# Semaphore declarations regrouped, and the hi/lo split of the first half of the MLA output moved within the stick-breaking head loop

A Trainium2 kernel in raw Bass, reviewed for correctness before it was run.

## The reference

~~~python
import math
import jax, jax.numpy as jnp
from jax import lax
import numpy as np
D_MODEL = 1024
BATCH = 1
SEQ = 512
DEPTH = 1
MEM_LEN = 256
MLA_HEADS = 8
MLA_Q_RANK = 256
MLA_KV_RANK = 128
MLA_NOPE = 64
MLA_ROPE = 32
MLA_V = 64
ROPE_THETA = 10000.0
SB_HEADS = 8
SB_HEAD_DIM = 64
X_HEADS = 4
X_HEAD_DIM = 128
D_FF = -(-8 * D_MODEL // (3 * 256)) * 256
Q_BLOCK = 128
EPS = 1e-6
SB_WIDTH = SB_HEADS * SB_HEAD_DIM
IN_SPLITS = (MLA_Q_RANK, MLA_KV_RANK, MLA_ROPE, SB_WIDTH, SB_WIDTH, SB_WIDTH, D_MODEL, D_MODEL)
D_IN = MLA_Q_RANK + MLA_KV_RANK + MLA_ROPE + 3 * SB_WIDTH + 2 * D_MODEL
kernel_name = "hybrid_mla_stickbreaking_gated_block"
def rms_norm(x, g):
    xf = x.astype(jnp.float32)
    y = xf * lax.rsqrt(jnp.mean(xf * xf, axis=-1, keepdims=True) + EPS)
    return (y * g.astype(jnp.float32)).astype(x.dtype)
def rope_cos_sin(positions):
    inv_freq = ROPE_THETA ** (-jnp.arange(0, MLA_ROPE, 2, dtype=jnp.float32) / MLA_ROPE)
    ang = positions.astype(jnp.float32)[..., None] * inv_freq
    return jnp.cos(ang), jnp.sin(ang)
def apply_rope(x, cos, sin):
    half = x.shape[-1] // 2
    x1 = x[..., :half].astype(jnp.float32)
    x2 = x[..., half:].astype(jnp.float32)
    out = jnp.concatenate([x1 * cos - x2 * sin, x2 * cos + x1 * sin], axis=-1)
    return out.astype(x.dtype)
def mla_block(qb, blk, k, v):
    scale = 1.0 / math.sqrt(MLA_NOPE + MLA_ROPE)
    s = jnp.einsum('bqhd,bkhd->bhqk', qb, k).astype(jnp.float32) * scale
    q_pos = blk * Q_BLOCK + jnp.arange(Q_BLOCK)
    k_pos = jnp.arange(k.shape[1])
    mask = k_pos[None, :] <= q_pos[:, None]
    s = jnp.where(mask, s, jnp.finfo(jnp.float32).min)
    p = jax.nn.softmax(s, axis=-1).astype(v.dtype)
    return jnp.einsum('bhqk,bkhd->bqhd', p, v)
def stick_breaking_block(qb, blk, k, v):
    scale = 1.0 / math.sqrt(SB_HEAD_DIM)
    z = jnp.einsum('bqhd,bkhd->bhqk', qb, k).astype(jnp.float32) * scale
    q_pos = blk * Q_BLOCK + jnp.arange(Q_BLOCK)
    k_pos = jnp.arange(k.shape[1])
    mask = k_pos[None, :] < q_pos[:, None]
    log_beta = jax.nn.log_sigmoid(z)
    log_one_minus = jnp.where(mask, jax.nn.log_sigmoid(-z), 0.0)
    suffix = lax.cumsum(log_one_minus, axis=3, reverse=True) - log_one_minus
    a = jnp.where(mask, jnp.exp(log_beta + suffix), 0.0).astype(v.dtype)
    return jnp.einsum('bhqk,bkhd->bqhd', a, v)
def blocked_attend(block_fn, q, k, v):
    b, s, h, dq = q.shape
    dv = v.shape[-1]
    nb = s // Q_BLOCK
    qb = q.reshape(b, nb, Q_BLOCK, h, dq).transpose(1, 0, 2, 3, 4)
    out = lax.map(lambda a: block_fn(a[0], a[1], k, v), (qb, jnp.arange(nb)))
    return out.transpose(1, 0, 2, 3, 4).reshape(b, s, h * dv)
def setup_inputs(seed: int = 0) -> dict:
    key = jax.random.key(seed)
    ks = jax.random.split(key, 24)
    def w(k, shape, fan_in):
        return jax.random.normal(k, shape, jnp.float32) * (fan_in ** -0.5)
    def gain(k, shape):
        return 1.0 + 0.01 * jax.random.normal(k, shape, jnp.float32)
    L = DEPTH
    return {
        "x": jax.random.normal(ks[0], (BATCH, SEQ, D_MODEL), jnp.float32),
        "mem": jax.random.normal(ks[1], (BATCH, MEM_LEN, D_MODEL), jnp.float32),
        "positions": jnp.broadcast_to(jnp.arange(SEQ, dtype=jnp.int32)[None, :], (BATCH, SEQ)),
        "g_mix": gain(ks[2], (L, D_MODEL)),
        "w_in": w(ks[3], (L, D_MODEL, D_IN), D_MODEL),
        "b_gate": 0.01 * jax.random.normal(ks[4], (L, 2, D_MODEL), jnp.float32),
        "g_q_lat": gain(ks[5], (L, MLA_Q_RANK)),
        "w_uq": w(ks[6], (L, MLA_Q_RANK, MLA_HEADS * (MLA_NOPE + MLA_ROPE)), MLA_Q_RANK),
        "g_kv_lat": gain(ks[7], (L, MLA_KV_RANK)),
        "w_ukv": w(ks[8], (L, MLA_KV_RANK, MLA_HEADS * (MLA_NOPE + MLA_V)), MLA_KV_RANK),
        "w_a_proj": w(ks[9], (L, MLA_HEADS * MLA_V, D_MODEL), MLA_HEADS * MLA_V),
        "w_b_proj": w(ks[10], (L, SB_WIDTH, D_MODEL), SB_WIDTH),
        "w_o": w(ks[11], (L, D_MODEL, D_MODEL), D_MODEL),
        "g_x": gain(ks[12], (L, D_MODEL)),
        "g_mem": gain(ks[13], (L, D_MODEL)),
        "w_xq": w(ks[14], (L, D_MODEL, X_HEADS * X_HEAD_DIM), D_MODEL),
        "w_xkv": w(ks[15], (L, D_MODEL, 2 * X_HEADS * X_HEAD_DIM), D_MODEL),
        "w_xo": w(ks[16], (L, X_HEADS * X_HEAD_DIM, D_MODEL), X_HEADS * X_HEAD_DIM),
        "g_ffn": gain(ks[17], (L, D_MODEL)),
        "w_gate": w(ks[18], (L, D_MODEL, D_FF), D_MODEL),
        "w_up": w(ks[19], (L, D_MODEL, D_FF), D_MODEL),
        "w_down": w(ks[20], (L, D_FF, D_MODEL), D_FF),
        "g_final": gain(ks[21], (D_MODEL,)),
    }
def reference(x, mem, positions, g_mix, w_in, b_gate, g_q_lat, w_uq, g_kv_lat, w_ukv,
              w_a_proj, w_b_proj, w_o, g_x, g_mem, w_xq, w_xkv, w_xo,
              g_ffn, w_gate, w_up, w_down, g_final):
    b, s, _ = x.shape
    m_len = mem.shape[1]
    cos, sin = rope_cos_sin(positions)
    split_points = list(np.cumsum(IN_SPLITS)[:-1])
    for l in range(DEPTH):
        h = rms_norm(x, g_mix[l])
        proj = h @ w_in[l]
        c_q, c_kv, k_r, sb_q, sb_k, sb_v, gate_a, gate_b = jnp.split(proj, split_points, axis=-1)
        q = (rms_norm(c_q, g_q_lat[l]) @ w_uq[l]).reshape(b, s, MLA_HEADS, MLA_NOPE + MLA_ROPE)
        q_rope = apply_rope(q[..., MLA_NOPE:], cos[:, :, None, :], sin[:, :, None, :])
        q_a = jnp.concatenate([q[..., :MLA_NOPE], q_rope], axis=-1)
        kv = (rms_norm(c_kv, g_kv_lat[l]) @ w_ukv[l]).reshape(b, s, MLA_HEADS, MLA_NOPE + MLA_V)
        k_r = apply_rope(k_r, cos, sin)
        k_a = jnp.concatenate(
            [kv[..., :MLA_NOPE], jnp.broadcast_to(k_r[:, :, None, :], (b, s, MLA_HEADS, MLA_ROPE))], axis=-1)
        v_a = kv[..., MLA_NOPE:]
        o_a = blocked_attend(mla_block, q_a, k_a, v_a)
        o_b = blocked_attend(
            stick_breaking_block,
            sb_q.reshape(b, s, SB_HEADS, SB_HEAD_DIM),
            sb_k.reshape(b, s, SB_HEADS, SB_HEAD_DIM),
            sb_v.reshape(b, s, SB_HEADS, SB_HEAD_DIM))
        merged = (jax.nn.sigmoid(gate_a + b_gate[l, 0]) * (o_a @ w_a_proj[l])
                  + jax.nn.sigmoid(gate_b + b_gate[l, 1]) * (o_b @ w_b_proj[l]))
        x = x + merged @ w_o[l]
        hx = rms_norm(x, g_x[l])
        mn = rms_norm(mem, g_mem[l])
        xq = (hx @ w_xq[l]).reshape(b, s, X_HEADS, X_HEAD_DIM)
        xkv = (mn @ w_xkv[l]).reshape(b, m_len, 2, X_HEADS, X_HEAD_DIM)
        xs = jnp.einsum('bqhd,bkhd->bhqk', xq, xkv[:, :, 0]).astype(jnp.float32) / math.sqrt(X_HEAD_DIM)
        xp = jax.nn.softmax(xs, axis=-1).astype(x.dtype)
        xo = jnp.einsum('bhqk,bkhd->bqhd', xp, xkv[:, :, 1]).reshape(b, s, X_HEADS * X_HEAD_DIM)
        x = x + xo @ w_xo[l]
        hf = rms_norm(x, g_ffn[l])
        x = x + (jax.nn.silu(hf @ w_gate[l]) * (hf @ w_up[l])) @ w_down[l]
    return rms_norm(x, g_final)
_drawn_inputs = setup_inputs
def setup_inputs(seed=0):
    import zlib
    import numpy as np
    out = dict(_drawn_inputs(seed))
    spreads = {}
    factors = {'g_mix': 8.0,
     'b_gate': 8.0,
     'g_q_lat': 8.0,
     'g_kv_lat': 8.0,
     'g_x': 8.0,
     'g_mem': 8.0,
     'g_ffn': 8.0,
     'g_final': 5.482}
    for name, (base, spread) in spreads.items():
        noise = np.random.default_rng([zlib.crc32(name.encode()), seed]).standard_normal(out[name].shape)
        drawn = base * np.exp(spread * noise) if base else spread * noise
        out[name] = __import__('jax').numpy.asarray(drawn.astype(out[name].dtype))
    for name, factor in factors.items():
        out[name] = (out[name] * factor).astype(out[name].dtype)
    return out
~~~

## The kernel before

This version passed the check below.

Parts that the change does not touch are left out, as marked.

~~~python
from contextlib import ExitStack
import concourse.bass as bass
import numpy as np
from concourse import mybir
from concourse.alu_op_type import AluOpType as ALU
F32 = mybir.dt.float32
F32R = mybir.dt.float32r
I32 = mybir.dt.int32
ACT = mybir.ActivationFunctionType
AX_X = mybir.AxisListType.X
P = 128
S = 512
D = 1024
KD = D // P
MEM = 256
NH = 8
NOPE, ROPE, DV = 64, 32, 64
QK = NOPE + ROPE
QR, KVR = 256, 128
SBH, SBD = 8, 64
XH, XD = 4, 128
FF = 2816
KF = FF // P
EPS = 1e-6
MLA_SCALE = QK ** -0.5
SB_SCALE = SBD ** -0.5
X_SCALE = XD ** -0.5
NEG = -1.0e30
HALF_PI = float(np.pi / 2)
KB = 1024
NT = S // P
C_CQ, C_CKV, C_KR = 0, QR, QR + KVR
C_SBQ = C_KR + ROPE
C_SBK = C_SBQ + SBH * SBD
C_SBV = C_SBK + SBH * SBD
C_GA = C_SBV + SBH * SBD
U_CQ, U_SB, U_GATE, U_MERGE, U_WO, U_XV, U_XKQ, U_XO, U_FFN, U_DOWN, U_END = (
    0, 4, 16, 32, 40, 48, 52, 60, 64, 108, 132)
G_CQ, G_SB, G_GATE, G_MERGE, G_WO, G_XKQ, G_XO, G_FFN, G_DOWN, G_END = (
    0, 4, 16, 32, 48, 56, 64, 72, 116, 124)
SB_FIRST = 3
SB_FILL = (2, 1, 1, 1, 1, 1, 1, 1)
# ... lines 43 to 45 left out
OFF = (0, 512, 896, 1152)
CAUSAL = 1408
PT_STEP = 384
DOWN_K = (8, 8, 6)
R_MIX, R_X, R_MEM, R_FFN, R_FINAL, R_BIAS, R_Q, R_KV, R_ALL = 0, 8, 16, 24, 32, 40, 56, 58, 59
def build(nc, x, mem, positions, g_mix, w_in, b_gate, g_q_lat, w_uq, g_kv_lat, w_ukv, w_a_proj,
          w_b_proj, w_o, g_x, g_mem, w_xq, w_xkv, w_xo, g_ffn, w_gate, w_up, w_down, g_final,
          signed_freq, out):
    with ExitStack() as ctx:
# ... lines 55 to 59 left out
        def sem(name):
            return ctx.enter_context(nc.semaphore(name))
# ... lines 62 to 144 left out
        mem_junk = area("mem_junk", [P, D], F32, 24)
        mn_hi = area("mn_hi", [P, KD, MEM], F32R, 0)
        mn_lo = area("mn_lo", [P, KD, MEM], F32R, 8)
        xk_hi = area("xk_hi", [P, 4, MEM], F32R, 24)
        xk_lo = area("xk_lo", [P, 4, MEM], F32R, 28)
        xv_hi = area("xv_hi", [P, 2, S], F32R, 56)
        xv_lo = area("xv_lo", [P, 2, S], F32R, 60)
        xq_hi = area("xq_hi", [P, 4, S], F32R, 64)
        xq_lo = area("xq_lo", [P, 4, S], F32R, 72)
        xq_raw = [area(f"xq_raw{b}", [P, S], F32, 80 + 2 * b) for b in range(2)]
        xp = [area(f"xp{b}", [P, 4, MEM], F32, (84, 115)[b]) for b in range(2)]
        xpT_hi = area("xpT_hi", [P, 2, S], F32R, 16)
        xpT_lo = area("xpT_lo", [P, 2, S], F32R, 20)
        late_hi = [area(f"late_hi{n}", [P, 1024], F32R, 8 * n) for n in range(2)]
        late_lo = [area(f"late_lo{n}", [P, 1024], F32R, 4 + 8 * n) for n in range(2)]
        xo_hi = area("xo_hi", [P, 4, S], F32R, 91)
        xo_lo = area("xo_lo", [P, 4, S], F32R, 99)
        f_hi = area("f_hi", [P, KF, S], F32R, 0)
        f_lo = area("f_lo", [P, KF, S], F32R, 44)
        end_hi = sb("end_hi", [P, 1024], F32R, 0)
        end_lo = sb("end_lo", [P, 1024], F32R, 16 * KB)
        g_t = [area(f"g_t{b}", [P, S], F32, 107 + 2 * b) for b in range(2)]
        u_t = [area(f"u_t{b}", [P, S], F32, 111 + 2 * b) for b in range(2)]
        yT = area("yT", [P, 4, S], F32, 88)
        y_nat = area("y_nat", [P, NT, D], F32, 104)
        ps = [ctx.enter_context(nc.psum_tensor(f"ps{b}", [P, S], F32)) for b in range(8)]
        raw_in = [sem(f"raw_in{s}") for s in range(2)]
        hi_done = sem("hi_done")
        lo_done = sem("lo_done")
        unit_done = sem("unit_done")
        evac = sem("evac")
        more_in = [sem(f"more_in{n}") for n in range(2)]
        x_in = [sem(f"x_in{q}") for q in range(4)]
        gain_mix_in, gains_in, pos_in, wu_in, mem_in, y_out = map(sem, ("gain_mix_in", "gains_in", "pos_in", "wu_in", "mem_in", "y_out"))
        pool_const = sem("pool_const")
        const_r = sem("const_r")
        gains_T, gains_ok = sem("gains_T"), sem("gains_ok")
        x_T = sem("x_T")
        x_kept = sem("x_kept")
        h_hi_ok, h_lo_ok = sem("h_hi_ok"), sem("h_lo_ok")
        sq_ok, sq_added = sem("sq_ok"), sem("sq_added")
        sum_clear = sem("sum_clear")
        stat_ok, rs_ok = sem("stat_ok"), sem("rs_ok")
        ln_ok, sq_kv_ok = sem("ln_ok"), sem("sq_kv_ok")
        freq_in = sem("freq_in")
        trig_arg, trig_ok = sem("trig_arg"), sem("trig_ok")
        dve_step, act_step, pool_step = sem("dve_step"), sem("act_step"), sem("pool_step")
        wu_hi_ok, wu_lo_ok = sem("wu_hi_ok"), sem("wu_lo_ok")
        cn_ok, c_hi_ok, c_lo_ok = sem("cn_ok"), sem("c_hi_ok"), sem("c_lo_ok")
        kr_ok, kr_hi_ok, kr_lo_ok = sem("kr_ok"), sem("kr_hi_ok"), sem("kr_lo_ok")
        va_mm, va_hi_ok, va_lo_ok = sem("va_mm"), sem("va_hi_ok"), sem("va_lo_ok")
        proj_mm = sem("proj_mm")
        dve_rope = sem("dve_rope")
        rope_ok, qk_hi_ok, qk_lo_ok, rope_lo_ok = map(sem, ("rope_ok", "qk_hi_ok", "qk_lo_ok", "rope_lo_ok"))
        s_mm, s_ok, e_ok, r_ok, p_ok = map(sem, ("s_mm", "s_ok", "e_ok", "r_ok", "p_ok"))
        t_mm, pt_hi_ok, pt_lo_ok = sem("t_mm"), sem("pt_hi_ok"), sem("pt_lo_ok")
        pv_mm, o_ok = sem("pv_mm"), sem("o_ok")
        pt_zero_ok, sp_zero_ok = sem("pt_zero_ok"), sem("sp_zero_ok")
        vT_mm, vb_hi_ok, vb_lo_ok = sem("vT_mm"), sem("vb_hi_ok"), sem("vb_lo_ok")
        qk_b_hi_ok, qk_b_lo_ok = sem("qk_b_hi_ok"), sem("qk_b_lo_ok")
        z_mm, z_ok, l_ok, sp_ok, sp_hi_ok, sp_lo_ok = map(sem, ("z_mm", "z_ok", "l_ok", "sp_ok", "sp_hi_ok", "sp_lo_ok"))
        w_mm, a_ok, a_hi_ok, a_lo_ok = sem("w_mm"), sem("a_ok"), sem("a_hi_ok"), sem("a_lo_ok")
        pvb_mm, ob_hi_ok, ob_ok = sem("pvb_mm"), sem("ob_hi_ok"), sem("ob_ok")
        sig_ok, oa_hi_ok, oa_lo_ok = sem("sig_ok"), sem("oa_hi_ok"), sem("oa_lo_ok")
        m_ok, m_hi_ok, m_lo_ok = sem("m_ok"), sem("m_hi_ok"), sem("m_lo_ok")
        mem_sq, mem_rs = sem("mem_sq"), sem("mem_rs")
        mem_n, mem_T, mn_hi_ok, mn_lo_ok = sem("mem_n"), sem("mem_T"), sem("mn_hi_ok"), sem("mn_lo_ok")
        xv_hi_ok, xv_lo_ok, xk_hi_ok = sem("xv_hi_ok"), sem("xv_lo_ok"), sem("xk_hi_ok")
        xo_mm = sem("xo_mm")
        xq_hi_ok, xq_lo_ok = sem("xq_hi_ok"), sem("xq_lo_ok")
        xs_mm, xs_max, xe_ok, xp_ok = sem("xs_mm"), sem("xs_max"), sem("xe_ok"), sem("xp_ok")
        xt_mm, xt_hi_ok, xt_lo_ok = sem("xt_mm"), sem("xt_hi_ok"), sem("xt_lo_ok")
        xpv_mm, xo_hi_ok, xo_lo_ok = sem("xpv_mm"), sem("xo_hi_ok"), sem("xo_lo_ok")
        silu_ok, f_ok, f_hi_ok, f_lo_ok = sem("silu_ok"), sem("f_ok"), sem("f_hi_ok"), sem("f_lo_ok")
        y_ok, yT_mm, y_rs, y_left, y_right = map(sem, ("y_ok", "yT_mm", "y_rs", "y_left", "y_right"))
        end_mm, end_ok = sem("end_mm"), sem("end_ok")
        def fl(ap):
            return ap.bitcast(F32)
        def tile(t, m, n=1):
            return t[:, m:m + n, :] if isinstance(m, int) else t[:, bass.ds(m, n), :]
        def col(t, m):
            return t[:, m:m + 1] if isinstance(m, int) else t[:, bass.ds(m, 1)]
        def bank(b, n=1, w=S):
            return ps[b][:, 0:w].rearrange("p (a n) -> p a n", a=n)
        def cols(base, m, w=P):
            return base[:, :, m:m + w] if isinstance(m, int) else base[:, :, bass.ds(m, w)]
        def repeat(eng, first, n, body):
            with eng.Fori(first, first + n) as i:
                body(i)
        class Steps:
            def __init__(self, eng, s):
                self.eng, self.sem, self.n = eng, s, 0
            def link(self, ins):
                ins.then_inc(self.sem, 1)
                self.n += 1
                self.eng.wait_ge(self.sem, self.n)
        w_in_v = w_in[0].rearrange("(k p) n -> p k n", p=P)
        fills, u = [], U_SB + SB_FIRST
        for n in SB_FILL:
            fills.append(list(range(u, u + n)))
            u += n
        S_BANK, S_COL = (2, 2, 3, 7), (0, 256, 0, 0)
        P_AT = (0, 128, 384, 768)
        T_BANK, T_COL = (4, 4, 5, 6), (0, 128, 0, 0)
        VA_BANK, V_BANK = (2, 3, 6, 7), (1, 7)
        FIRST_HI = (1, 3, 4)
        BEHIND = (0, 2, 4, 5)
        XO_BANK = (0, 1, 7, 3, 2, 4, 5, 6)
        END_BANKS = (1, 6)
        DONE = (1, 1, 2, 3)
        block = ctx.enter_context(nc.Block())
        @block.sync
        def _(sp):
            def load3(u, s, src, k, free=None):
                sp.wait_ge(lo_done, u - 1 if free is None else free)
                w = src.shape[2]
                sp.dma_start(raw[s][:, 0:k * w].rearrange("p (k n) -> p k n", k=k), src).then_inc(raw_in[s], 16)
            for n, (c, w) in enumerate(((C_CQ, P), (C_CQ + P, P), (C_CKV, P), (C_KR - NOPE, QK))):
                if n == 2:
                    sp.wait_ge(x_in[-1], 16)
                dst = (raw + raw_more)[n][:, 0:KD * w].rearrange("p (k n) -> p k n", k=KD)
                sp.dma_start(dst, cols(w_in_v, c, w)).then_inc((raw_in + more_in)[n], 16)
                if n == 0:
                    sp.dma_start(gain_rows[0:8, :], g_mix[0].rearrange("(k p) -> k p", p=P)).then_inc(gain_mix_in, 16)
            rows = ((g_x[0], R_X, 8), (g_mem[0], R_MEM, 8), (g_ffn[0], R_FFN, 8), (g_final, R_FINAL, 8),
                    (b_gate[0].rearrange("a n -> (a n)"), R_BIAS, 16), (g_q_lat[0], R_Q, 2), (g_kv_lat[0], R_KV, 1))
            for src, row, count in rows:
                sp.dma_start(gain_rows[row:row + count, :], src.rearrange("(k p) -> k p", p=P)).then_inc(gains_in, 16)
            sp.dma_start(wu_raw[:, 0:1536].rearrange("p (k n) -> p k n", k=2),
                         w_uq[0].rearrange("(k p) n -> p k n", p=P)).then_inc(wu_in, 16)
            sp.dma_start(wu_raw[:, 1536:2560], w_ukv[0]).then_inc(wu_in, 16)
            for s in range(2):
                load3(U_SB + s, s, cols(w_in_v, C_SBQ + P * s), KD, free=s + 1)
# ... lines 278 to 320 left out
            for t in range(NT):
                sp.wait_ge(y_left, t + 1)
                sp.wait_ge(y_right, t + 1)
                sp.dma_start(out[0, t * P:(t + 1) * P, :], y_nat[:, t, :]).then_inc(y_out, 16)
            sp.wait_ge(y_out, 16 * NT)
# ... lines 326 to 713 left out
        def _(act):
# ... lines 715 to 773 left out
            for n, size, b in ((0, QR, 7), (1, KVR, 6)):
                act.wait_ge(stat_ok, N_CQ + n + 1)
                act.activation(rs_c[n][:, :], ps[b][:, :], ACT.Ln, scale=1.0 / size, bias=eps_c).then_inc(ln_ok, 1)
            exp_and_ln()
            for n in range(2):
                act.wait_ge(ln_ok, N_CQ + n + 1)
                act.activation(rs_c[n][:, :], rs_c[n][:, :], ACT.Exp, scale=-0.5).then_inc(rs_ok, 1)
            act.wait_ge(kr_ok, 1)
            act.wait_ge(unit_done, 4)
# ... lines 783 to 792 left out
            def stage_hi(h):
                b = h % 2
                act.wait_ge(proj_mm, 2 * h + 1)
                if h >= 2:
                    act.wait_ge(s_mm, 3 * (h - 1))
                act.activation(q_hi[b][0:NOPE, :], ps[4][0:NOPE, :], ACT.Copy).then_inc(qk_hi_ok, 1)
                act.wait_ge(proj_mm, 2 * h + 2)
                act.activation(k_hi[b][0:NOPE, :], ps[5][0:NOPE, :], ACT.Copy).then_inc(qk_hi_ok, 1)
            def stage_rope_hi(h):
                act.wait_ge(rope_ok, h + 1)
                act.activation(q_hi[h % 2][r, :], roped[r, :], ACT.Copy).then_inc(qk_hi_ok, 1)
            def mla_out(h):
                act.wait_ge(pv_mm, h + 1)
                rows = slice(h % 2 * DV, (h % 2 + 1) * DV)
                act.activation(oa[rows, h // 2, :], ps[6][rows, :], ACT.Copy).then_inc(o_ok, 1)
            def sb_stage_hi(h):
                rows = slice(h % 2 * SBD, (h % 2 + 1) * SBD)
                if h >= 2:
                    act.wait_ge(z_mm, 4 * (h - 1))
                act.activation(k_st[h % 2][rows, :], sbk[rows, h // 2, :], ACT.Copy).then_inc(qk_b_hi_ok, 1)
                act.activation(qq_hi[h % 2][rows, :], sbq[rows, h // 2, :], ACT.Copy).then_inc(qk_b_hi_ok, 1)
# ... lines 814 to 816 left out
            for h in range(NH):
                for i in range(NT):
                    p = probs[:, P_AT[i]:P_AT[i] + (i + 1) * P]
                    act.wait_ge(s_ok, 4 * h + i + 1)
                    act.activation(p, p, ACT.Exp, bias=stat[:, i:i + 1], scale=-1.0,
                                   accum_out=stat[:, 8 + i:9 + i]).then_inc(e_ok, 1)
                if h + 1 < NH:
                    stage_hi(h + 1)
                else:
                    sb_stage_hi(0)
                act.wait_ge(r_ok, h + 1)
                act.wait_ge(e_ok, 4 * h + 4)
                for i in range(NT):
                    p = probs[:, P_AT[i]:P_AT[i] + (i + 1) * P]
                    act.activation(p, p, ACT.Copy, scale=stat[:, 12 + i:13 + i]).then_inc(p_ok, 1)
                if h >= 1:
                    mla_out(h - 1)
# ... lines 834 to 843 left out
            def softplus(h):
                for n, j in enumerate((3, 2, 1, 0)):
                    st = stick[:, S_AT[j]:S_AT[j] + S - j * P]
                    act.wait_ge(z_ok, 4 * h + n + 1)
                    if h >= 1:
                        act.wait_ge(a_lo_ok, 4 * (h - 1) + n + 1)
                    d0 = j * P - Q0[j]
                    steps.link(act.activation(st, ps[5 - j][:, d0:d0 + S - j * P], ACT.Abs))
                    steps.link(act.activation(st, st, ACT.Exp, scale=-1.0))
                    act.activation(st, st, ACT.Ln, bias=one_c).then_inc(l_ok, 1)
            def softplus_hi(h):
                for n, j in enumerate((3, 2, 1, 0)):
                    w = S - j * P
                    act.wait_ge(sp_ok, 4 * h + n + 1)
                    if h >= 1 and n == 0:
                        act.wait_ge(w_mm, 4 * h)
                    d = OFF[j] + j * P - Q0[j]
                    act.activation(sp_hi[:, d:d + w], stick[:, S_AT[j]:S_AT[j] + w], ACT.Copy).then_inc(sp_hi_ok, 1)
            def v_hi(tiles):
                for t in tiles:
                    act.wait_ge(vT_mm, t + 1)
                    act.activation(vb_hi[:, t, :], ps[V_BANK[t % 2]][:, :], ACT.Copy).then_inc(vb_hi_ok, 1)
            S_AT = (0, 512, 896, 1152)
            softplus(0)
            v_hi((0, 1))
            softplus_hi(0)
            split_hi(U_GATE + 1, 1)
            mla_out(NH - 1)
            v_hi((2, 3))
            def sb_out(h):
                act.wait_ge(pvb_mm, h + 1)
                rows = slice(h % 2 * SBD, (h % 2 + 1) * SBD)
                act.activation(ob_hi[rows, h // 2, :], ps[6][rows, :], ACT.Copy).then_inc(ob_hi_ok, 1)
            for h in range(SBH):
                if h >= 1:
                    softplus(h)
                    softplus_hi(h)
                if h >= 1:
                    u = U_GATE + 2 * h
                    split_hi(u + 1, (u + 1) % 2)
                    sb_out(h - 1)
                if h + 1 < SBH:
                    sb_stage_hi(h + 1)
                if h >= SBH - 2:
                    act.wait_ge(qk_b_lo_ok, 4 * (4 if h == SBH - 2 else SBH))
                    t = 2 * (h - SBH + 2)
                    act.activation(oa_hi[:, t:t + 2, :], oa[:, t:t + 2, :], ACT.Copy).then_inc(oa_hi_ok, 1)
                for n, j in enumerate((3, 2, 1, 0)):
                    w = S - j * P
                    act.wait_ge(w_mm, 4 * h + n + 1)
                    act.wait_ge(sp_lo_ok, 4 * h + n + 1)
                    d0 = j * P - Q0[j]
                    act.activation(stick[:, S_AT[j]:S_AT[j] + w], ps[5 - j][:, d0:d0 + w], ACT.Exp).then_inc(a_ok, 1)
                for n, j in enumerate((3, 2, 1, 0)):
                    w = S - j * P
                    act.wait_ge(a_ok, 4 * h + n + 1)
                    if h >= 1 and n == 0:
                        act.wait_ge(pvb_mm, h)
                    d = OFF[j] + j * P - Q0[j]
                    act.activation(a_hi[:, d:d + w], stick[:, S_AT[j]:S_AT[j] + w], ACT.Copy).then_inc(a_hi_ok, 1)
                u = U_GATE + 2 * h + 1
                split_hi(u + 1, (u + 1) % 2)
            split_hi(U_MERGE + 1, 1)
            act.preload_act_table_set("sigmoid_and_others")
            sb_out(SBH - 1)
            act.wait_ge(evac, G_MERGE)
            def merge(t):
                for part in range(2):
                    for b in range(2):
                        g = tile(gates, 8 * part + 2 * t + b)
                        act.activation(g, g, ACT.Sigmoid, bias=col(gains, R_BIAS + 8 * part + 2 * t + b)).then_inc(sig_ok, 1)
                    split_hi(U_MERGE + 2 * t + 2 + part, part)
                for b in range(2):
                    act.wait_ge(m_ok, 2 * t + b + 1)
                    act.activation(tile(m_hi, 2 * t + b), tile(gates, 2 * t + b), ACT.Copy).then_inc(m_hi_ok, 1)
            repeat(act, 0, 4, merge)
            act.preload_act_table_set("natural_log")
            act.wait_ge(mem_sq, 2)
            steps.link(act.activation(stat_x[:, 4:6], stat_x[:, 4:6], ACT.Ln, scale=1.0 / D, bias=eps_c))
            exp_and_ln()
            act.activation(stat_x[:, 4:6], stat_x[:, 4:6], ACT.Exp, scale=-0.5).then_inc(mem_rs, 1)
            def wo(i):
                for s in range(2):
                    m = 2 * i + s
                    split_hi(U_WO + m + 2, s)
                    act.wait_ge(evac, G_WO + m + 1)
                    square(Q_X2 + m, tile(xT, m))
                    gained(h_hi, m, tile(xT, m), R_X, h_hi_ok)
            wo(0)
            for m in range(KD):
                act.wait_ge(mem_T, m // 2 + 1)
                act.activation(mn_hi[:, m, :], ps[4 + m // 2][:, m % 2 * MEM:(m % 2 + 1) * MEM], ACT.Copy,
                               scale=gains[:, R_MEM + m:R_MEM + m + 1]).then_inc(mn_hi_ok, 1)
                if m == 3:
                    wo(1)
# ... lines 939 to 946 left out
            for t in range(2):
                act.activation(xv_hi[:, t, :], ps[4 + t][:, :], ACT.Copy).then_inc(xv_hi_ok, 1)
            def x_keys(h):
                if h:
                    split_hi(U_XKQ + 2 * h + 1, 1)
                act.wait_ge(unit_done, U_XKQ + 2 * h + 1)
                act.activation(xk_hi[:, h, :], ps[0][:, 0:MEM], ACT.Copy).then_inc(xk_hi_ok, 1)
            def x_queries(h):
                split_hi(U_XKQ + 2 * h + 2, 0)
                act.wait_ge(evac, G_XKQ + 2 * h + 2)
                act.activation(xq_hi[:, h, :], xq_raw[h % 2][:, :], ACT.Copy).then_inc(xq_hi_ok, 1)
            def x_exp(h):
                if h >= 1:
                    act.wait_ge(xp_ok, 4 * h)
                for i in range(NT):
                    act.wait_ge(xs_max, 2 * h + i // 2 + 1)
                    act.activation(xp[h % 2][:, i, :], ps[2 + i // 2][:, i % 2 * MEM:(i % 2 + 1) * MEM], ACT.Exp,
                                   bias=stat_x[:, 8 + i:9 + i], scale=X_SCALE,
                                   accum_out=stat_x[:, 12 + i:13 + i]).then_inc(xe_ok, 1)
            def x_turned(h):
                for j in range(2):
# ... lines 968 to 1134 left out
        def _(dve):
# ... lines 1136 to 1228 left out
            for t in range(NT):
                dve.wait_ge(va_hi_ok, t + 1)
                dve.tensor_tensor(va_lo[:, t, :], ps[VA_BANK[t]][:, :], fl(va_hi[:, t, :]), ALU.subtract).then_inc(va_lo_ok, 1)
            def stage_lo(h):
                b = h % 2
                dve.wait_ge(proj_mm, 2 * h + 1)
                if h >= 1:
                    dve.wait_ge(rope_lo_ok, h)
                else:
                    dve.wait_ge(kr_lo_ok, 2)
                dve.wait_ge(qk_hi_ok, 3 * h + 1)
                dve.stream_shuffle(swapped[r, :], ps[4][r, :], swap).then_inc(dve_rope, 1)
                dve.tensor_tensor(roped[r, :], ps[4][r, :], cos_t[r, :], ALU.mult).then_inc(dve_rope, 1)
                dve.tensor_tensor(q_lo[b][0:NOPE, :], ps[4][0:NOPE, :], fl(q_hi[b][0:NOPE, :]), ALU.subtract).then_inc(qk_lo_ok, 1)
                dve.wait_ge(qk_hi_ok, 3 * h + 2)
                dve.tensor_tensor(k_lo[b][0:NOPE, :], ps[5][0:NOPE, :], fl(k_hi[b][0:NOPE, :]), ALU.subtract).then_inc(qk_lo_ok, 1)
            def stage_rope_lo(h):
                dve.wait_ge(qk_hi_ok, 3 * h + 3)
                dve.tensor_tensor(q_lo[h % 2][r, :], roped[r, :], fl(q_hi[h % 2][r, :]), ALU.subtract).then_inc(rope_lo_ok, 1)
            def sb_stage_lo(h):
                b, p = h % 2, h // 2
                rows, other = (slice(x * SBD, (x + 1) * SBD) for x in (b, 1 - b))
                dve.wait_ge(qk_b_hi_ok, 2 * h + 1)
                dve.tensor_tensor(k_st[b][other, :], sbk[rows, p, :], fl(k_st[b][rows, :]), ALU.subtract).then_inc(qk_b_lo_ok, 1)
                dve.wait_ge(qk_b_hi_ok, 2 * h + 2)
                dve.tensor_tensor(qq_lo[b][rows, :], sbq[rows, p, :], fl(qq_hi[b][rows, :]), ALU.subtract).then_inc(qk_b_lo_ok, 1)
                dve.tensor_copy(qq_hi[b][other, :], qq_hi[b][rows, :]).then_inc(qk_b_lo_ok, 1)
                dve.wait_ge(qk_b_lo_ok, 4 * h + 2)
                dve.tensor_copy(qq_lo[b][other, :], qq_lo[b][rows, :]).then_inc(qk_b_lo_ok, 1)
            S_AT = (0, 512, 896, 1152)
            def sb_mask(h):
                for n, j in enumerate((3, 2, 1, 0)):
                    d0 = j * P - Q0[j]
                    dve.wait_ge(z_mm, 4 * h + n + 1)
                    dve.tensor_tensor(ps[5 - j][:, d0:d0 + P], ps[5 - j][:, d0:d0 + P], mask_kq[:, :], ALU.add).then_inc(z_ok, 1)
            def sb_softplus(h):
                for n, j in enumerate((3, 2, 1, 0)):
                    w, d0 = S - j * P, j * P - Q0[j]
                    st = stick[:, S_AT[j]:S_AT[j] + w]
                    dve.wait_ge(l_ok, 4 * h + n + 1)
                    dve.scalar_tensor_tensor(out=st, in0=ps[5 - j][:, d0:d0 + w], scalar=0.0, in1=st,
                                             op0=ALU.max, op1=ALU.add).then_inc(sp_ok, 1)
            def sb_softplus_lo(h):
                for n, j in enumerate((3, 2, 1, 0)):
                    w = S - j * P
                    d = OFF[j] + j * P - Q0[j]
                    dve.wait_ge(sp_hi_ok, 4 * h + n + 1)
                    dve.tensor_tensor(sp_lo[:, d:d + w], stick[:, S_AT[j]:S_AT[j] + w], fl(sp_hi[:, d:d + w]), ALU.subtract).then_inc(sp_lo_ok, 1)
            def sb_out_lo(h):
                rows = slice(h % 2 * SBD, (h % 2 + 1) * SBD)
                dve.wait_ge(ob_hi_ok, h + 1)
                dve.tensor_tensor(ob_lo[rows, h // 2, :], ps[6][rows, :], fl(ob_hi[rows, h // 2, :]), ALU.subtract).then_inc(ob_ok, 1)
            dve.wait_ge(pool_const, 6)
            stage_lo(0)
# ... lines 1283 to 1288 left out
            for base in (0, 1664):
                dve.memset(pT[:, base + 3 * PT_STEP + 256:base + 3 * PT_STEP + 384].bitcast(mybir.dt.uint32), 0).then_inc(pt_zero_ok, 1)
            for h in range(NH):
                for i in range(NT):
                    w = (i + 1) * P
                    dve.wait_ge(s_mm, 3 * h + DONE[i])
                    if h >= 1 and i == 0:
                        dve.wait_ge(t_mm, 3 * h)
                    dve.tensor_tensor_reduce(out=probs[:, P_AT[i]:P_AT[i] + w], in0=ps[S_BANK[i]][:, S_COL[i]:S_COL[i] + w],
                                             in1=mask_row[:, S - w:S], scale=-MLA_SCALE, scalar=3.0e38,
                                             op0=ALU.add, op1=ALU.min, accum_out=stat[:, i:i + 1]).then_inc(s_ok, 1)
                dve.wait_ge(e_ok, 4 * h + 4)
                dve.reciprocal(stat[:, 12:16], stat[:, 8:12]).then_inc(r_ok, 1)
                if h + 1 < NH:
                    stage_lo(h + 1)
                else:
                    sb_stage_lo(0)
                u = fills[h][-1]
                split_lo(u + 1, (u + 1) % 2)
                if h + 1 < NH:
                    stage_rope_lo(h + 1)
                if h + 1 == NH:
                    sb_epilogue(u)
                for i in range(NT):
                    dve.wait_ge(pt_hi_ok, 4 * h + max(i + 1, 2))
                    v = slice(i * P, i * P + (i + 1) * PT_STEP)
                    hi = pT[:, v].rearrange("p (j c) -> p j c", c=PT_STEP)[:, :, 0:P]
                    lo = pT[:, 1664 + v.start:1664 + v.stop].rearrange("p (j c) -> p j c", c=PT_STEP)[:, :, 0:P]
                    src = ps[T_BANK[i]][:, T_COL[i]:T_COL[i] + (i + 1) * P].rearrange("p (a n) -> p a n", a=i + 1)
                    dve.tensor_tensor(lo, src, fl(hi), ALU.subtract).then_inc(pt_lo_ok, 1)
                if h + 1 < NH:
                    sb_epilogue(u)
            def v_lo(tiles):
                for t in tiles:
                    dve.wait_ge(vb_hi_ok, t + 1)
                    dve.tensor_tensor(vb_lo[:, t, :], ps[V_BANK[t % 2]][:, :], fl(vb_hi[:, t, :]), ALU.subtract).then_inc(vb_lo_ok, 1)
            sb_mask(0)
            sb_softplus(0)
            v_lo((0, 1))
            sb_softplus_lo(0)
            split_lo(U_GATE + 1, 1)
            dve.wait_ge(o_ok, NH)
            gate_epilogue(U_GATE)
            v_lo((2, 3))
            for h in range(SBH):
                if h >= 1:
                    sb_mask(h)
                    sb_softplus(h)
                    sb_softplus_lo(h)
                if h >= 1:
                    u = U_GATE + 2 * h
                    split_lo(u + 1, (u + 1) % 2)
                    sb_out_lo(h - 1)
                    gate_epilogue(u)
                if h + 1 < SBH:
                    sb_stage_lo(h + 1)
                if h >= SBH - 2:
                    t = 2 * (h - SBH + 2)
                    dve.wait_ge(oa_hi_ok, h - SBH + 3)
                    dve.tensor_tensor(oa_lo[:, t:t + 2, :], oa[:, t:t + 2, :], fl(oa_hi[:, t:t + 2, :]), ALU.subtract).then_inc(oa_lo_ok, 1)
                for n, j in enumerate((3, 2, 1, 0)):
                    w = S - j * P
                    d = OFF[j] + j * P - Q0[j]
                    dve.wait_ge(a_hi_ok, 4 * h + n + 1)
                    dve.tensor_tensor(a_lo[:, d:d + w], stick[:, S_AT[j]:S_AT[j] + w], fl(a_hi[:, d:d + w]), ALU.subtract).then_inc(a_lo_ok, 1)
                u = U_GATE + 2 * h + 1
                split_lo(u + 1, (u + 1) % 2)
                gate_epilogue(u)
            split_lo(U_MERGE + 1, 1)
            sb_out_lo(SBH - 1)
            def merge(t):
                for part in range(2):
                    dve.wait_ge(unit_done, U_MERGE + 2 * t + 1 + part)
                    dve.wait_ge(sig_ok, 4 * t + 2 + 2 * part)
                    for b in range(2):
                        g = tile(gates, 8 * part + 2 * t + b)
                        dve.tensor_tensor(g, bank(2 * part + b), g, ALU.mult).then_inc(evac, 1)
                    split_lo(U_MERGE + 2 * t + 2 + part, part)
                for b in range(2):
                    dve.wait_ge(evac, G_MERGE + 4 * t + 3 + b)
                    dve.tensor_tensor(tile(gates, 2 * t + b), tile(gates, 2 * t + b), tile(gates, 8 + 2 * t + b), ALU.add).then_inc(m_ok, 1)
                for b in range(2):
                    dve.wait_ge(m_hi_ok, 2 * t + b + 1)
                    dve.tensor_tensor(tile(m_lo, 2 * t + b), tile(gates, 2 * t + b), fl(tile(m_hi, 2 * t + b)), ALU.subtract).then_inc(m_lo_ok, 1)
            repeat(dve, 0, 4, merge)
            def residual(m, b):
                dve.tensor_tensor(tile(xT, m), bank(b), tile(xT, m), ALU.add).then_inc(evac, 1)
            dve.wait_ge(mem_rs, 1)
            for t in range(2):
                dve.tensor_scalar(mem_nat[:, t, :], mem_nat[:, t, :], stat_x[:, 4 + t:5 + t], None, ALU.mult).then_inc(mem_n, 1)
            def wo(i):
                for s in range(2):
                    m = 2 * i + s
                    dve.wait_ge(unit_done, U_WO + m + 1)
                    residual(m, s)
# ... lines 1384 to 1386 left out
            for m in range(KD):
                dve.wait_ge(mn_hi_ok, m // 2 * 2 + 2)
                dve.scalar_tensor_tensor(out=mn_lo[:, m, :], in0=ps[4 + m // 2][:, m % 2 * MEM:(m % 2 + 1) * MEM],
                                         scalar=gains[:, R_MEM + m:R_MEM + m + 1],
                                         in1=fl(mn_hi[:, m, :]), op0=ALU.mult, op1=ALU.subtract).then_inc(mn_lo_ok, 1)
                if m == 3:
                    wo(1)
# ... lines 1394 to 1396 left out
            for t in range(2):
                dve.wait_ge(xv_hi_ok, t + 1)
                dve.tensor_tensor(xv_lo[:, t, :], ps[4 + t][:, :], fl(xv_hi[:, t, :]), ALU.subtract).then_inc(xv_lo_ok, 1)
            dve.wait_ge(rs_ok, N_X2 + 1)
            def x_keys(h):
                if h:
                    split_lo(U_XKQ + 2 * h + 1, 1)
                dve.wait_ge(xk_hi_ok, h + 1)
                dve.tensor_tensor(xk_lo[:, h, :], ps[0][:, 0:MEM], fl(xk_hi[:, h, :]), ALU.subtract).then_inc(evac, 1)
            def x_queries(h):
                dve.wait_ge(unit_done, U_XKQ + 2 * h + 2)
                dve.tensor_tensor(xq_raw[h % 2][:, :], ps[1][:, :], rs[:, :], ALU.mult).then_inc(evac, 1)
                dve.wait_ge(xq_hi_ok, h + 1)
                dve.tensor_tensor(xq_lo[:, h, :], xq_raw[h % 2][:, :], fl(xq_hi[:, h, :]), ALU.subtract).then_inc(xq_lo_ok, 1)
            def x_softmax(h):
                for c in range(2):
                    dve.wait_ge(xs_mm, 2 * h + c + 1)
                    if h >= 1 and c == 0:
                        dve.wait_ge(xe_ok, 4 * h)
                    steps.link(dve.reduce_max(stat_x[:, 4 + 2 * c:6 + 2 * c], bank(2 + c, 2), AX_X))
                    dve.tensor_scalar(stat_x[:, 8 + 2 * c:10 + 2 * c], stat_x[:, 4 + 2 * c:6 + 2 * c], -X_SCALE, None, ALU.mult).then_inc(xs_max, 1)
                dve.wait_ge(xe_ok, 4 * h + 4)
                steps.link(dve.reciprocal(stat_x[:, 16:20], stat_x[:, 12:16]))
                for i in range(NT):
                    dve.tensor_scalar(xp[h % 2][:, i, :], xp[h % 2][:, i, :], stat_x[:, 16 + i:17 + i], None, ALU.mult).then_inc(xp_ok, 1)
                if h + 1 < XH:
                    split_lo(U_XKQ + 2 * h + 4, 0)
            def late_split(n):
                dve.wait_ge(hi_done, U_XO + 3 + n)
                dve.tensor_tensor(late_lo[n][:, :], raw[n][:, :], fl(late_hi[n][:, :]), ALU.subtract).then_inc(lo_done, 1)
            x_keys(0)
            split_lo(U_XKQ + 2, 0)
            x_queries(0)
            x_keys(1)
            for h in range(XH):
# ... lines 1432 to 1436 left out
                for j in range(2):
                    dve.wait_ge(xt_hi_ok, 2 * h + j + 1)
                    dve.tensor_tensor(xpT_lo[:, j, :], ps[4 + j][:, :], fl(xpT_hi[:, j, :]), ALU.subtract).then_inc(xt_lo_ok, 1)
                if h + 2 < XH:
                    x_keys(h + 2)
                elif h + 2 == XH:
                    split_lo(U_XO + 1, 1)
                dve.wait_ge(xo_hi_ok, h + 1)
                dve.tensor_tensor(xo_lo[:, h, :], ps[6][:, :], fl(xo_hi[:, h, :]), ALU.subtract).then_inc(xo_lo_ok, 1)
            def xo_residual(v, b):
                dve.wait_ge((xo_mm, unit_done)[b], (v + 1, U_XO + v + 1)[b])
                residual(2 * v + b, XO_BANK[2 * v + b])
            late_split(1)
# ... lines 1450 to 1510 left out
_INS = ["x", "mem", "positions", "g_mix", "w_in", "b_gate", "g_q_lat", "w_uq", "g_kv_lat", "w_ukv", "w_a_proj",
        "w_b_proj", "w_o", "g_x", "g_mem", "w_xq", "w_xkv", "w_xo", "g_ffn", "w_gate", "w_up", "w_down", "g_final"]
def kernel(**inputs):
# ... lines 1514 to 1521 left out
    args = [nc.dram_tensor(f"in_{n}", a.shape, _mybir.dt.from_np(a.dtype), kind="ExternalInput").ap() for n, a in arrays.items()]
    args.append(nc.dram_tensor("out_y", (1, S, D), _mybir.dt.float32, kind="ExternalOutput").ap())
# ... lines 1524 to 1527 left out
~~~

## The change

The semaphore declarations are regrouped by phase, with no change to the set of names. The hi/lo split of the MLA output `oa` becomes a pair of helpers, `mla_out_hi` on ScalarE and `mla_out_lo` on VectorE. The first half now runs at the end of head `SBH - 2`, after that head's weights and next weight unit are split, so it no longer delays the exponentials of that head. The second half stays in the last head, before its exponentials.

~~~diff
--- before.py
+++ after.py
@@ -168,57 +168,68 @@
         yT = area("yT", [P, 4, S], F32, 88)
         y_nat = area("y_nat", [P, NT, D], F32, 104)
         ps = [ctx.enter_context(nc.psum_tensor(f"ps{b}", [P, S], F32)) for b in range(8)]
         raw_in = [sem(f"raw_in{s}") for s in range(2)]
+        more_in = [sem(f"more_in{n}") for n in range(2)]
         hi_done = sem("hi_done")
         lo_done = sem("lo_done")
         unit_done = sem("unit_done")
         evac = sem("evac")
-        more_in = [sem(f"more_in{n}") for n in range(2)]
         x_in = [sem(f"x_in{q}") for q in range(4)]
-        gain_mix_in, gains_in, pos_in, wu_in, mem_in, y_out = map(sem, ("gain_mix_in", "gains_in", "pos_in", "wu_in", "mem_in", "y_out"))
+        gain_mix_in, gains_in = sem("gain_mix_in"), sem("gains_in")
+        pos_in, freq_in = sem("pos_in"), sem("freq_in")
+        wu_in, mem_in = sem("wu_in"), sem("mem_in")
+        y_out = sem("y_out")
         pool_const = sem("pool_const")
         const_r = sem("const_r")
         gains_T, gains_ok = sem("gains_T"), sem("gains_ok")
-        x_T = sem("x_T")
-        x_kept = sem("x_kept")
+        dve_step, act_step, pool_step = sem("dve_step"), sem("act_step"), sem("pool_step")
+        x_T, x_kept = sem("x_T"), sem("x_kept")
         h_hi_ok, h_lo_ok = sem("h_hi_ok"), sem("h_lo_ok")
         sq_ok, sq_added = sem("sq_ok"), sem("sq_added")
         sum_clear = sem("sum_clear")
-        stat_ok, rs_ok = sem("stat_ok"), sem("rs_ok")
-        ln_ok, sq_kv_ok = sem("ln_ok"), sem("sq_kv_ok")
-        freq_in = sem("freq_in")
+        sq_kv_ok = sem("sq_kv_ok")
+        stat_ok = sem("stat_ok")
+        ln_ok, rs_ok = sem("ln_ok"), sem("rs_ok")
         trig_arg, trig_ok = sem("trig_arg"), sem("trig_ok")
-        dve_step, act_step, pool_step = sem("dve_step"), sem("act_step"), sem("pool_step")
         wu_hi_ok, wu_lo_ok = sem("wu_hi_ok"), sem("wu_lo_ok")
         cn_ok, c_hi_ok, c_lo_ok = sem("cn_ok"), sem("c_hi_ok"), sem("c_lo_ok")
         kr_ok, kr_hi_ok, kr_lo_ok = sem("kr_ok"), sem("kr_hi_ok"), sem("kr_lo_ok")
         va_mm, va_hi_ok, va_lo_ok = sem("va_mm"), sem("va_hi_ok"), sem("va_lo_ok")
         proj_mm = sem("proj_mm")
-        dve_rope = sem("dve_rope")
-        rope_ok, qk_hi_ok, qk_lo_ok, rope_lo_ok = map(sem, ("rope_ok", "qk_hi_ok", "qk_lo_ok", "rope_lo_ok"))
-        s_mm, s_ok, e_ok, r_ok, p_ok = map(sem, ("s_mm", "s_ok", "e_ok", "r_ok", "p_ok"))
+        dve_rope, rope_ok = sem("dve_rope"), sem("rope_ok")
+        qk_hi_ok, qk_lo_ok = sem("qk_hi_ok"), sem("qk_lo_ok")
+        rope_lo_ok = sem("rope_lo_ok")
+        s_mm, s_ok = sem("s_mm"), sem("s_ok")
+        e_ok, r_ok, p_ok = sem("e_ok"), sem("r_ok"), sem("p_ok")
         t_mm, pt_hi_ok, pt_lo_ok = sem("t_mm"), sem("pt_hi_ok"), sem("pt_lo_ok")
+        pt_zero_ok = sem("pt_zero_ok")
         pv_mm, o_ok = sem("pv_mm"), sem("o_ok")
-        pt_zero_ok, sp_zero_ok = sem("pt_zero_ok"), sem("sp_zero_ok")
+        sp_zero_ok = sem("sp_zero_ok")
         vT_mm, vb_hi_ok, vb_lo_ok = sem("vT_mm"), sem("vb_hi_ok"), sem("vb_lo_ok")
         qk_b_hi_ok, qk_b_lo_ok = sem("qk_b_hi_ok"), sem("qk_b_lo_ok")
-        z_mm, z_ok, l_ok, sp_ok, sp_hi_ok, sp_lo_ok = map(sem, ("z_mm", "z_ok", "l_ok", "sp_ok", "sp_hi_ok", "sp_lo_ok"))
-        w_mm, a_ok, a_hi_ok, a_lo_ok = sem("w_mm"), sem("a_ok"), sem("a_hi_ok"), sem("a_lo_ok")
+        z_mm, z_ok, l_ok = sem("z_mm"), sem("z_ok"), sem("l_ok")
+        sp_ok, sp_hi_ok, sp_lo_ok = sem("sp_ok"), sem("sp_hi_ok"), sem("sp_lo_ok")
+        w_mm, a_ok = sem("w_mm"), sem("a_ok")
+        a_hi_ok, a_lo_ok = sem("a_hi_ok"), sem("a_lo_ok")
         pvb_mm, ob_hi_ok, ob_ok = sem("pvb_mm"), sem("ob_hi_ok"), sem("ob_ok")
         sig_ok, oa_hi_ok, oa_lo_ok = sem("sig_ok"), sem("oa_hi_ok"), sem("oa_lo_ok")
         m_ok, m_hi_ok, m_lo_ok = sem("m_ok"), sem("m_hi_ok"), sem("m_lo_ok")
-        mem_sq, mem_rs = sem("mem_sq"), sem("mem_rs")
-        mem_n, mem_T, mn_hi_ok, mn_lo_ok = sem("mem_n"), sem("mem_T"), sem("mn_hi_ok"), sem("mn_lo_ok")
-        xv_hi_ok, xv_lo_ok, xk_hi_ok = sem("xv_hi_ok"), sem("xv_lo_ok"), sem("xk_hi_ok")
-        xo_mm = sem("xo_mm")
+        mem_sq, mem_rs, mem_n = sem("mem_sq"), sem("mem_rs"), sem("mem_n")
+        mem_T, mn_hi_ok, mn_lo_ok = sem("mem_T"), sem("mn_hi_ok"), sem("mn_lo_ok")
+        xv_hi_ok, xv_lo_ok = sem("xv_hi_ok"), sem("xv_lo_ok")
+        xk_hi_ok = sem("xk_hi_ok")
         xq_hi_ok, xq_lo_ok = sem("xq_hi_ok"), sem("xq_lo_ok")
-        xs_mm, xs_max, xe_ok, xp_ok = sem("xs_mm"), sem("xs_max"), sem("xe_ok"), sem("xp_ok")
+        xs_mm, xs_max, xe_ok, xp_ok = map(sem, ("xs_mm", "xs_max", "xe_ok", "xp_ok"))
         xt_mm, xt_hi_ok, xt_lo_ok = sem("xt_mm"), sem("xt_hi_ok"), sem("xt_lo_ok")
         xpv_mm, xo_hi_ok, xo_lo_ok = sem("xpv_mm"), sem("xo_hi_ok"), sem("xo_lo_ok")
-        silu_ok, f_ok, f_hi_ok, f_lo_ok = sem("silu_ok"), sem("f_ok"), sem("f_hi_ok"), sem("f_lo_ok")
-        y_ok, yT_mm, y_rs, y_left, y_right = map(sem, ("y_ok", "yT_mm", "y_rs", "y_left", "y_right"))
+        xo_mm = sem("xo_mm")
+        silu_ok, f_ok = sem("silu_ok"), sem("f_ok")
+        f_hi_ok, f_lo_ok = sem("f_hi_ok"), sem("f_lo_ok")
         end_mm, end_ok = sem("end_mm"), sem("end_ok")
+        y_ok = sem("y_ok")
+        yT_mm, y_rs = sem("yT_mm"), sem("y_rs")
+        y_left, y_right = sem("y_left"), sem("y_right")
         def fl(ap):
             return ap.bitcast(F32)
         def tile(t, m, n=1):
             return t[:, m:m + n, :] if isinstance(m, int) else t[:, bass.ds(m, n), :]
@@ -873,8 +884,11 @@
             def sb_out(h):
                 act.wait_ge(pvb_mm, h + 1)
                 rows = slice(h % 2 * SBD, (h % 2 + 1) * SBD)
                 act.activation(ob_hi[rows, h // 2, :], ps[6][rows, :], ACT.Copy).then_inc(ob_hi_ok, 1)
+            def mla_out_hi(half):
+                t = 2 * half
+                act.activation(oa_hi[:, t:t + 2, :], oa[:, t:t + 2, :], ACT.Copy).then_inc(oa_hi_ok, 1)
             for h in range(SBH):
                 if h >= 1:
                     softplus(h)
                     softplus_hi(h)
@@ -883,12 +897,11 @@
                     split_hi(u + 1, (u + 1) % 2)
                     sb_out(h - 1)
                 if h + 1 < SBH:
                     sb_stage_hi(h + 1)
-                if h >= SBH - 2:
-                    act.wait_ge(qk_b_lo_ok, 4 * (4 if h == SBH - 2 else SBH))
-                    t = 2 * (h - SBH + 2)
-                    act.activation(oa_hi[:, t:t + 2, :], oa[:, t:t + 2, :], ACT.Copy).then_inc(oa_hi_ok, 1)
+                if h == SBH - 1:
+                    act.wait_ge(qk_b_lo_ok, 4 * SBH)
+                    mla_out_hi(1)
                 for n, j in enumerate((3, 2, 1, 0)):
                     w = S - j * P
                     act.wait_ge(w_mm, 4 * h + n + 1)
                     act.wait_ge(sp_lo_ok, 4 * h + n + 1)
@@ -902,8 +915,11 @@
                     d = OFF[j] + j * P - Q0[j]
                     act.activation(a_hi[:, d:d + w], stick[:, S_AT[j]:S_AT[j] + w], ACT.Copy).then_inc(a_hi_ok, 1)
                 u = U_GATE + 2 * h + 1
                 split_hi(u + 1, (u + 1) % 2)
+                if h == SBH - 2:
+                    act.wait_ge(qk_b_lo_ok, 4 * 4)
+                    mla_out_hi(0)
             split_hi(U_MERGE + 1, 1)
             act.preload_act_table_set("sigmoid_and_others")
             sb_out(SBH - 1)
             act.wait_ge(evac, G_MERGE)
@@ -1329,8 +1345,12 @@
             split_lo(U_GATE + 1, 1)
             dve.wait_ge(o_ok, NH)
             gate_epilogue(U_GATE)
             v_lo((2, 3))
+            def mla_out_lo(half):
+                t = 2 * half
+                dve.wait_ge(oa_hi_ok, half + 1)
+                dve.tensor_tensor(oa_lo[:, t:t + 2, :], oa[:, t:t + 2, :], fl(oa_hi[:, t:t + 2, :]), ALU.subtract).then_inc(oa_lo_ok, 1)
             for h in range(SBH):
                 if h >= 1:
                     sb_mask(h)
                     sb_softplus(h)
@@ -1341,19 +1361,19 @@
                     sb_out_lo(h - 1)
                     gate_epilogue(u)
                 if h + 1 < SBH:
                     sb_stage_lo(h + 1)
-                if h >= SBH - 2:
-                    t = 2 * (h - SBH + 2)
-                    dve.wait_ge(oa_hi_ok, h - SBH + 3)
-                    dve.tensor_tensor(oa_lo[:, t:t + 2, :], oa[:, t:t + 2, :], fl(oa_hi[:, t:t + 2, :]), ALU.subtract).then_inc(oa_lo_ok, 1)
+                if h == SBH - 1:
+                    mla_out_lo(1)
                 for n, j in enumerate((3, 2, 1, 0)):
                     w = S - j * P
                     d = OFF[j] + j * P - Q0[j]
                     dve.wait_ge(a_hi_ok, 4 * h + n + 1)
                     dve.tensor_tensor(a_lo[:, d:d + w], stick[:, S_AT[j]:S_AT[j] + w], fl(a_hi[:, d:d + w]), ALU.subtract).then_inc(a_lo_ok, 1)
                 u = U_GATE + 2 * h + 1
                 split_lo(u + 1, (u + 1) % 2)
+                if h == SBH - 2:
+                    mla_out_lo(0)
                 gate_epilogue(u)
             split_lo(U_MERGE + 1, 1)
             sb_out_lo(SBH - 1)
             def merge(t):
~~~

## The check

The check is the build for the chip, then a run in the instruction-level simulator with its race detector on. The run must end, and the outputs must be finite and agree with the reference within bounds. The ways it can end:

A. it passes
B. a data race: two accesses to the same memory (SBUF, PSUM or DRAM) that nothing orders, a PSUM bank conflict among them
C. a semaphore race: a wait that different increments can meet, or an increment or clear that is not ordered with a wait and can change what the wait sees
D. deadlock or hang: instructions wait on each other for ever, whether the build finds the cycle, the simulator stops, or the run times out
E. NaN or inf turns up in an output or on the way
F. wrong values: finite, but they differ from the reference by more than the check allows
G. a read of memory that was never written or still holds another tile's data, or an access out of bounds
H. the build refuses the kernel: no space, an operand or instruction that the hardware rules do not allow, or a check of the builder such as low-precision accumulation
I. the chip stops the program with an error

## The review, before the run

**Semaphore set.** Matched name by name, every semaphore of the old list occurs once in the new one, including `freq_in`, `sq_kv_ok`, `pt_zero_ok`, `sp_zero_ok`, `xo_mm` and `y_ok`. There are about 125, under the 256 the Trainium skill's overview page gives. Only allocation order changes, and no shown line uses a semaphore by number.

**`oa_hi_ok` counts.** ScalarE increments once at the end of h=6 (`mla_out_hi(0)`) and once in h=7 (`mla_out_hi(1)`). VectorE waits `half + 1`, so 1 in h=6 and 2 in h=7. The old expression `h - SBH + 3` gave the same values. `oa_lo_ok` still reaches 2, first half first.

**Reuse of the memory under `oa_hi`.** The wait on `qk_b_lo_ok` suggests that `oa_hi` lies over the q/k source tiles. Each `sb_stage_lo` adds 4. Heads 0 to 3 make 16, reached in loop trip 2. All eight make 32, reached in trip 6. Half 0 still waits `4 * 4` and half 1 still waits `4 * SBH`. Half 0 now runs later on both engines, so every wait that preceded it still does. No earlier reader can lose its order.

**Read of `oa` after its write.** The VectorE page of the Trainium skill warns that same-engine program order alone does not make a read after a write safe, so the ScalarE-to-ScalarE pair needs a chain.
- `mla_out` increments `o_ok`.
- VectorE passes `dve.wait_ge(o_ok, NH)` before head loop trip 0.
- The sixteenth `qk_b_lo_ok` comes from `sb_stage_lo(3)` in trip 2, so the wait of 16 implies that all of `oa` has landed.

**Read of `oa_hi` on VectorE.** `dve.wait_ge(oa_hi_ok, half + 1)` stands directly before the subtract.

**Deadlock in trip 6.** U_GATE is 16, so u = 29.
- ScalarE order: exponentials, `a_hi`, `split_hi(30, 0)`, `mla_out_hi(0)`.
- VectorE order: `a_lo`, `split_lo(30, 0)`, `mla_out_lo(0)`, `gate_epilogue(29)`.
- The low split of unit 30 takes the high split as input, so `gate_epilogue(29)` already came behind `split_hi(30)`. The new wait adds one copy whose own threshold, 16, was met trips earlier.
- ScalarE next needs `z_ok` of head 7, which VectorE gives after `gate_epilogue(29)`. Nothing before that needs a later ScalarE step, so there is no cycle.

**Removed early waits.** In trip 6 the exponentials no longer follow the wait of 16, but they wait on `w_mm` and `sp_lo_ok` of head 6. `a_lo` waits on `a_hi_ok` of the same head. Neither relied on the moved pair.

**Buffers written between the old and new places.** ScalarE writes `stick`, `a_hi` and a high weight slot; VectorE writes `a_lo` and a low weight slot. In the old order these came after the `oa_hi` write, so an overlap would already have destroyed it.

**Later users.** The tensor engine needs these operands only for the merge, after the gate units. Half 1 and `sb_out_lo(SBH - 1)` still come after half 0 on VectorE. A wait on `oa_lo_ok` or on the last `ob_ok` therefore still covers half 0.

**Shapes and numerics.** Both helpers use the same `[P, 2, S]` slices, Copy and subtract as before. They touch no PSUM bank. `t` is local to each helper, and the visible code does not use the old loop variable afterwards. Both helpers are defined before the loop that calls them.

**Least trusted place.** Left-out code might reuse `oa[:, 0:2]`, for example for the `mem` load, behind a proxy signalled between the old and new places: `a_lo_ok` at 28, or the `lo_done` step for unit 30. Such a wait would no longer cover the half-0 read and would be a data race. A wait on `oa_lo_ok`, or any signal from trip 7 after half 1, stays good. No shown line uses such a proxy, and `oa_lo_ok` exists for that purpose.

Chances: A 88%, B 5%, C 1%, D 2%, E 0.5%, F 1.5%, G 0.5%, H 1%, I 0.5%.

Forecast: A.

## The result

The version passed the check.

## Which parts matter

Each of these was run through the same check:

- the change without its part at lines 182 to 191 (from `x_T = sem("x_T")`) of the kernel before: was refused by the build ("AssertionError: semaphore name "freq_in" already allocated /   line 1545, in kernel: build(nc, *args) /   line 192, in build: freq_in = sem("freq_in")")
- the change without its part at lines 197 to 221 (from `dve_rope = sem("dve_rope")`) of the kernel before: passed the check

## Why

Two things changed: the order in which semaphores are allocated, and the place where half 0 of `oa` is split. The run passed.

**Names.** A regrouping can lose a name or declare it twice. In the new list `freq_in` stands with `pos_in`, and its old line is gone. The run without the part at lines 182 to 191 kept the old line beside the new one, and the build refused it: `semaphore name "freq_in" already allocated`. So the removal of that old line is needed once the name stands higher up. The run without the part at lines 197 to 221 passed, because that part holds the same names before and after. There the order of allocation decides nothing.

**Thresholds under half 0.** `act.wait_ge(qk_b_lo_ok, 4 * 4)` moved with the copy. `sb_stage_lo` adds 4 per head, and `sb_stage_lo(3)` runs in trip h=2, so the value 16 is reached long before the end of trip h=6. On VectorE that stage comes after `dve.wait_ge(o_ok, NH)`. The same wait therefore also shows that all eight `mla_out` copies into `oa` have finished.

**Pairing.** `mla_out_hi(0)` gives the first `oa_hi_ok` and `mla_out_hi(1)` the second. `dve.wait_ge(oa_hi_ok, half + 1)` asks for 1 and then 2. Half 0 still comes first on both engines, so `oa_lo_ok` keeps its order of meaning.

**Order of the two engines.** At the end of trip h=6 ScalarE does `split_hi(u + 1, (u + 1) % 2)` and then `mla_out_hi(0)`. VectorE does `split_lo(u + 1, (u + 1) % 2)` and then `mla_out_lo(0)`. Both come before the work of trip h=7.

A small slip here would have hung the kernel (not run). Suppose `mla_out_hi(0)` stood after `softplus(7)`. ScalarE would then have `softplus(7)` first and the copy second, while VectorE has `mla_out_lo(0)` first and `sb_mask(7)` second. `softplus(7)` waits for `z_ok` at 29. After seven heads that count is 28, and `sb_mask(7)` gives the next one. VectorE would wait for the copy and ScalarE for the mask.

**What lost an earlier neighbour.** The exponentials of trip h=6 no longer stand behind the half-0 copy. They keep `w_mm` and `sp_lo_ok` of their own head, and `a_lo` keeps `a_hi_ok`. No printed line uses one of these to order an access to `oa`, `oa_hi` or `oa_lo`.

**Not settled.** No run takes out the moved copy or the moved subtract alone, so the argument for them rests on reading. The placement of `oa`, `oa_hi` and `oa_lo`, the bodies of `split_hi`, `split_lo` and `gate_epilogue`, and the later users of `oa_lo_ok` are not printed. The pass shows only that this run ended, with no race reported and with values in bounds. No timing is shown, so whether the move saves time is open.

## On a chip

The Trainium skill's VectorE page warns of a trn2 bug in which a high rate of semaphore increments from one engine can deadlock another. This kernel increments a semaphore after nearly every printed instruction, and nothing shown says whether the simulator models that bug or whether the move is faster on a chip.

## The review in hindsight

The forecast was right. Two steps decided it: counting `qk_b_lo_ok` to 16 in trip h=2 and 32 in trip h=6, and laying out the two engine orders at the end of trip h=6. The name-by-name comparison of the semaphores also held. The run that declared `freq_in` twice shows that this comparison was worth making, since the build refuses such a slip.

One step was stated more firmly than the printed code allows: "Nothing before that needs a later ScalarE step". The body of `gate_epilogue` is not printed. The bullet before it carries the argument better: the epilogue already came behind the split of unit 30, and the new wait adds one copy whose own threshold was met trips earlier.

The place named as least trusted, a reuse of `oa[:, 0:2]` behind another signal, was a fair doubt that the printed lines could not close. The run reported no race there.

## What to carry to other kernels

When semaphore declarations are regrouped, compare the old and new names one by one and see that each occurs once: the build here refuses a name declared twice, while a reorder with the same names passed. When a producer and consumer pair moves within a loop, carry each wait along with its instruction, recount its threshold by trip, and write out both engines' orders up to the next place where they wait on each other. Program order on one engine does not by itself make a read after a write safe, as the warning cited in the review says, so find the semaphore chain that covers it at the new place too.
